# A change to a kernel

A Trainium2 kernel in Tile for eight cores. Each change is traced through the code before it is run; then its result is given, and at the end why.

## The inputs

From the reference program:

~~~python
D_MODEL = 1024
BATCH = 1
SEQ = 256
DEPTH = 1
ATTN_HEADS = 8
ATTN_WIDTH = D_MODEL // 2
ATTN_HEAD_DIM = ATTN_WIDTH // ATTN_HEADS
MLSTM_HEADS = 4
MLSTM_WIDTH = D_MODEL - ATTN_WIDTH
MLSTM_HEAD_DIM = MLSTM_WIDTH // MLSTM_HEADS
IN_COLS = 3 * ATTN_WIDTH + 2 * MLSTM_WIDTH
CONV_WIDTH = 4
MLSTM_CHUNK = 64
MOBA_BLOCK = 256
MOBA_TOPK = 3
MOBA_QCHUNK = 32
D_FF = ((8 * D_MODEL // 3 + 127) // 128) * 128
N_MOD = 9
EPS = 1e-6
kernel_name = 'hymba_moba_mlstm_macaron_adaln'
_first_inputs = setup_float32
_narrow_inputs = setup_float32
~~~

The reference program's inputs, by name, type and shape, before any split over the cores:

~~~text
x: bfloat16 [1, 256, 1024]
c: bfloat16 [1, 1024]
w_ada: bfloat16 [1, 1024, 9216]
b_ada: bfloat16 [1, 9216]
ffn1_norm: bfloat16 [1, 1024]
ffn1_w_gate: bfloat16 [1, 1024, 2816]
ffn1_w_up: bfloat16 [1, 1024, 2816]
ffn1_w_down: bfloat16 [1, 2816, 1024]
mix_norm: bfloat16 [1, 1024]
w_in: bfloat16 [1, 1024, 2560]
conv_w: bfloat16 [1, 4, 512]
conv_b: bfloat16 [1, 512]
w_q_m: bfloat16 [1, 4, 128, 128]
w_k_m: bfloat16 [1, 4, 128, 128]
w_v_m: bfloat16 [1, 4, 128, 128]
w_if: bfloat16 [1, 1536, 8]
b_if: bfloat16 [1, 8]
mlstm_norm: bfloat16 [1, 512]
mlstm_skip: bfloat16 [1, 512]
attn_norm: bfloat16 [1, 512]
w_out: bfloat16 [1, 1024, 1024]
ffn2_norm: bfloat16 [1, 1024]
ffn2_w_gate: bfloat16 [1, 1024, 2816]
ffn2_w_up: bfloat16 [1, 1024, 2816]
ffn2_w_down: bfloat16 [1, 2816, 1024]
final_norm: bfloat16 [1024]
~~~

## The kernel

This version passes the check below. Parts that the changes do not touch are left out, as marked.

~~~python
from concourse import bass, mybir
BF = mybir.dt.bfloat16
FH = mybir.dt.float16
F32 = mybir.dt.float32
I32 = mybir.dt.int32
AF = mybir.ActivationFunctionType
ALU = mybir.AluOpType
AX = mybir.AxisListType
ET = mybir.EngineType
ALL = ("core_a", "core_b", "hbm")
HEAD = ("core_a", "core_b")
EPS = 1e-6
def input_shard_spec():
    return {
        "c": (None, ALL),
        "w_ada": (None, ALL, None),
        "ffn1_w_gate": (None, None, ALL),
        "ffn1_w_up": (None, None, ALL),
        "ffn1_w_down": (None, ALL, None),
        "ffn2_w_gate": (None, None, ALL),
        "ffn2_w_up": (None, None, ALL),
        "ffn2_w_down": (None, ALL, None),
# ... lines 23 to 27 left out
        "w_if": (None, HEAD, None),
# ... lines 29 to 31 left out
def kernel(tc, ins, outs):
    nc = tc.nc
    G = [list(range(8))]
    V, S, PE, GP, SP = nc.vector, nc.scalar, nc.tensor, nc.gpsimd, nc.sync
    def after(dma, ev):
        tc.add_manual_dep(dma.ins, ev.ins.name, mybir.DependencyInfo(mybir.DependencyClass.Sync, mybir.DependencyReason.DATA), reason="load order")
# ... lines 38 to 40 left out
    ):
        def ps(name):
            return pa.tile([128, 512], F32, name=name, tag="a")
        def pst(name, dt=BF):
            return pa.tile([128, 1024], dt, name=name, tag="a")
        def T(name, shape, dt=F32):
            return sb.tile(list(shape), dt, name=name)
        ag1 = T("ag1", [128, 8, 16])
        ag2 = T("ag2", [128, 8, 8])
        ag3 = T("ag3", [128, 8, 16])
        ag4 = T("ag4", [128, 8, 32])
        r1 = [T(f"r1{h}", [128, 8, 128], BF) for h in "ab"]
        h2a = [T(f"h2{h}", [128, 8, 128], FH) for h in "ab"]
        gr = T("gr", [128, 8, 4])
        mixar = T("mixar", [64, 8, 32], BF)
        mixmr = T("mixmr", [128, 8, 32], BF)
        h3a = [T(f"h3{h}", [128, 8, 128], BF) for h in "ab"]
        r2 = [T(f"r2{h}", [128, 8, 128], BF) for h in "ab"]
        yall = [T(f"yall{h}", [32, 8, 512], BF) for h in "ab"]
        shared = [ag1, ag2, ag3, ag4, *r1, *h2a, gr, mixar, mixmr, *h3a, *r2, *yall]
        x_sb = T("x_sb", [128, 2, 1024], BF)
        ct = T("ct", [128, 1], BF)
        ada = T("ada", [128, 9216], BF)
        rows = T("rows", [104, 128], BF)
        wg1, wu1, wg2, wu2 = (T(n, [128, 8, 352], BF) for n in ("wg1", "wu1", "wg2", "wu2"))
        wd1, wd2 = (T(n, [128, 3, 1024], BF) for n in ("wd1", "wd2"))
        win = T("win", [128, 8, 448], BF)
        woa = T("woa", [64, 8, 1024], BF)
        wom = T("wom", [128, 4, 1024], BF)
        xown = T("xown", [32, 1024], BF)
        wqkv = T("wqkv", [128, 3, 128], BF)
        rows2 = T("rows2", [7, 128], BF)
        an_r = T("an_r", [8, 64], BF)
        wif = T("wif", [128, 3, 8], BF)
        bif = T("bif", [1, 8], BF)
        with (
            tc.collective(replica_groups=G, shared_outs=[t[:] for t in shared], sems=len(shared)) as cc,
            tc.manual_schedule(engines={ET.PE, ET.Activation, ET.DVE, ET.Pool, ET.SP}),
        ):
            sems = dict(zip([id(t) for t in shared], cc.sems))
            def exchange(dst, src, repeat=None, rearrange=None):
                kw = dict(repeat=repeat) if repeat else dict(rearrange=rearrange)
                s = sems[id(dst)]
                n = cc.remote_dma_broadcast_einops(dst[:], src, remote_sem=s, **kw)
                cc.wait_inc(s, n, acquire=[dst[:]])
            def allgather(dst, src):
                exchange(dst, src, repeat="R p f -> S p R f")
            def alltoall(dst, src):
                exchange(dst, src, rearrange="R p S f -> S p R f")
            x2d = ins["x"][0]
            wa = ins["w_ada"][0]
            def ld(dst, src, ev=None, eng=SP):
                d = eng.dma_start(out=dst, in_=src)
                if ev is not None:
                    after(d, ev)
                return d
            def kp(src):
                return src.rearrange("(k p) f -> p k f", p=128)
            def ld_ada(c0, c1, ev=None):
                ld(ada[:, c0 * 128:c1 * 128], wa[:, c0 * 128:c1 * 128], ev)
# ... lines 101 to 134 stand in the diff
                p = ps("warm")
# ... lines 136 to 148 stand in the diff
            def ada_piece(c0, c1, dst, nm, copy):
                p = ps(nm + "p")
                n = c1 - c0
                for j in range(n):
                    PE.matmul(p[:, j:j + 1], lhsT=ada[:, (c0 + j) * 128:(c0 + j + 1) * 128], rhs=ct[:], start=True, stop=True)
                snd = T(nm + "s", [128, n])
                e = copy(snd[:], p[:, 0:n])
                allgather(dst, snd[:])
                return e
            def ada_sum(c0, c1, src, nm):
                t = T(nm + "t", [128, c1 - c0])
                V.tensor_reduce(t[:], src[:].rearrange("p r c -> p c r"), axis=AX.X, op=ALU.add)
                V.tensor_tensor(mods[:, c0:c1], t[:], cons[:, c0:c1], ALU.add)
            def norm_scale(nm, sc_col, norm_col):
                t = T(nm, [128, 8])
                V.scalar_tensor_tensor(t[:], in0=mods[:, sc_col:sc_col + 8], scalar=1.0, in1=cons[:, norm_col:norm_col + 8], op0=ALU.add, op1=ALU.mult)
# ... lines 165 to 228 stand in the diff
                pd = {}
                def down(d, i):
                    f0, fs = FT[i]
                    if d not in pd:
                        pd[d] = ps(nm + "pd")
                    PE.matmul(pd[d][:, 0:256], lhsT=wd[0:fs, i, d * 128:(d + 1) * 128], rhs=act[0:fs, i, :], start=i == 0, stop=i == 2)
                for d in range(3):
                    down(d, 0)
                    down(d, 1)
                for d in range(3):
                    down(d, 2)
                ev = []
                for d in range(8):
                    if d >= 3:
                        for i in range(3):
                            down(d, i)
                    o = part[d // 4][:, :, (d % 4) * 32:(d % 4) * 32 + 32]
                    pv = pd[d][:, 0:256].rearrange("p (s t) -> p s t", s=8)
                    if d % 2:
                        e = V.tensor_scalar(o, pv, hg[:, d:d + 1], None, op0=ALU.mult)
                    else:
                        e = S.activation(o, pv, AF.Copy, scale=hg[:, d:d + 1])
# ... lines 251 to 256 stand in the diff
                for r in range(8):
                    PE.matmul(p[:, 0:128], lhsT=ident[:], rhs=recv[h][:, r, :], start=r == 0, stop=r == 7)
                return p
            def b3(ap):
                return ap.unsqueeze(2).to_broadcast([128, 4, 32])
            def r3(t):
                return t[:].unsqueeze(1).to_broadcast([128, 4, 32])
            def k3(ap):
                return ap.rearrange("p (k t) -> p k t", k=4)
            class Norm:
                def __init__(self, nm, A):
                    self.nm, self.A = nm, A
                    self.sq = T(nm + "sq", [128, 256], BF)
                    self.u = [T(f"{nm}u{h}", [128, 128]) for h in "ab"]
                    self.p = ps(nm + "ss")
                def half(self, x, h):
                    sl = slice(h * 128, h * 128 + 128)
                    S.activation(self.sq[:, sl], x[:, sl], AF.Square)
                    V.tensor_tensor(k3(self.u[h][:]), k3(x[:, sl]), b3(self.A[:, h * 4:h * 4 + 4]), ALU.mult)
                    for k in range(4 * h, 4 * h + 4):
                        PE.matmul(self.p[:, 0:32], lhsT=onesb[:], rhs=self.sq[:, k * 32:(k + 1) * 32], start=k == 0, stop=k == 7)
                def finish(self):
# ... lines 279 to 286 stand in the diff
                return e
            x0T = T("x0T", [128, 256])
            vec = T("vec", [128, 7])
            diag = T("diag", [128, 4, 128], BF)
            wT = T("wT", [128, 3, 128], BF)
            wif16 = T("wif16", [128, 3, 16], BF)
# ... lines 293 to 340 stand in the diff
            warm(16)
            def h2(k):
                return h2a[k // 4][:, :, (k % 4) * 32:(k % 4) * 32 + 32]
            def proj(p, c0, n):
                for k in range(8):
                    PE.matmul(p[0:n, 0:256], lhsT=win[:, k, c0:c0 + n], rhs=h2(k), start=k == 0, stop=k == 7)
# ... lines 347 to 366 stand in the diff
                PE.matmul(o, lhsT=xm[:, 4 + t * 128:132 + t * 128], rhs=wgate[:, 16:32], start=True, stop=False)
                PE.matmul(o, lhsT=onesb[0:1, :], rhs=b16[:], start=False, stop=False)
                PE.matmul(o, lhsT=xc[:, t * 128:(t + 1) * 128], rhs=wgate[:, 0:16], start=False, stop=True)
            gs = T("gs", [128, 8, 4])
            ev4 = V.tensor_copy(gs[:].rearrange("p s (t g) -> p t s g", t=2), p_g[:, 0:32].rearrange("p (t s g) -> p t s g", t=2, s=8))
# ... lines 372 to 390 stand in the diff
            for t in range(2):
                n = 128 * (t + 1)
                V.tensor_reduce(mx[:, t:t + 1], p_s[t][:, 0:n], axis=AX.X, op=ALU.max)
            V.tensor_scalar(mx[:], mx[:], -0.125, None, op0=ALU.mult)
# ... lines 395 to 525 stand in the diff
            V.tensor_scalar(g2p[:], mods[:, 40:48], 1.0, None, op0=ALU.add)
            for d in range(8):
                for r in range(4):
                    PE.matmul(p_w[d // 4][:, (d % 4) * 32:(d % 4) * 32 + 32], lhsT=wom[:, r, d * 128:(d + 1) * 128], rhs=mixmr[:, 2 * r, :], start=False, stop=d % 4 == 3 and r == 3, skip_group_check=True)
            x2 = T("x2", [128, 256])
            n3 = Norm("n3", A3)
            for h in range(2):
                sl = slice(h * 128, h * 128 + 128)
# ... lines 534 to 559 stand in the diff
~~~

## The check

Each version is built for the chip and then run in the instruction-level simulator with its race detector on. The run must end, and the outputs must be finite and agree with the reference within bounds. A version can fail by a data race, a semaphore race, a deadlock, NaN or inf, wrong values, a read of memory that it has not written, or a refusal by the build. The simulator fills memory that was never written with NaN and refuses most reads of bytes that still belong to an earlier tile. Tile gives a tile its slot at its first write; tiles of one tag take their slots in the order in which the code first writes them, while other ready work may be reordered; a deadlock over slots is found when the kernel is built.

## Change 1, to the kernel above

~~~diff
--- before.py
+++ after.py
@@ -101,34 +101,48 @@
             def ld_down(dst, src, ev=None):
                 ld(dst[:, 0:2, :], kp(src[0][0:256, :]), ev)
                 ld(dst[0:96, 2, :], src[0][256:352, :], ev)
+            S.preload_act_table_set("natural_log_exp_and_others")
+            ld_ada(0, 16)
+            ld(ct[:], ins["c"][0].rearrange("(p o) -> p o", o=1))
+            ld(rows[0:72, :], ins["b_ada"][0].rearrange("(r f) -> r f", f=128))
             ld(x_sb[:, 0, :], x2d[0:128, :])
             ld(x_sb[:, 1, :], x2d[128:256, :])
-            ld_ada(0, 16)
-            ld(ct[:], ins["c"][0].rearrange("(p o) -> p o", o=1), eng=S)
-            ld(rows[0:72, :], ins["b_ada"][0].rearrange("(r f) -> r f", f=128), eng=S)
             for i, n in enumerate(("ffn1_norm", "mix_norm", "ffn2_norm")):
-                ld(rows[72 + 8 * i:80 + 8 * i, :], ins[n][0].rearrange("(r f) -> r f", f=128), eng=S)
-            ld(rows[96:104, :], ins["final_norm"].rearrange("(r f) -> r f", f=128), eng=S)
-            ld(wg1[:], kp(ins["ffn1_w_gate"][0]))
-            S.preload_act_table_set("silu_and_others")
+                ld(rows[72 + 8 * i:80 + 8 * i, :], ins[n][0].rearrange("(r f) -> r f", f=128))
+            ld(rows[96:104, :], ins["final_norm"].rearrange("(r f) -> r f", f=128))
             ident = T("ident", [128, 128], BF)
             identh = T("identh", [128, 128], FH)
             identf = T("identf", [128, 128])
             onesb = T("onesb", [128, 128], BF)
-            onesf = T("onesf", [128, 128])
-            trif = T("trif", [128, 128])
+            onesf = T("onesf", [128, 256])
+            tri = T("tri", [128, 256])
+            ntri = T("ntri", [128, 256])
+            nones = T("nones", [1, 128])
             mask = T("mask", [128, 256], BF)
+            maskT = T("maskT", [128, 384], BF)
             xm = T("xm", [128, 260], FH)
+            vm = T("vm", [128, 2, 129], BF)
+            zrow = T("zrow", [1, 256])
+            epst = T("epst", [128, 1])
             dummy = T("dummy", [128, 256], BF)
+            V.memset(dummy[:], 0.0)
             GP.memset(ident[:], 0.0)
             GP.affine_select(ident[:], ident[:], pattern=[[1, 128]], compare_op=ALU.not_equal, fill=1.0, base=0, channel_multiplier=-1)
-            V.memset(dummy[:], 0.0)
+            V.memset(epst[:], EPS)
             V.memset(onesb[:], 1.0)
             V.memset(onesf[:], 1.0)
             V.memset(mask[:], 0.0)
+            V.memset(maskT[:], 0.0)
             V.memset(xm[:, 0:4], 0.0)
-            GP.affine_select(trif[:], onesf[:], pattern=[[1, 128]], compare_op=ALU.is_ge, fill=0.0, base=0, channel_multiplier=-1)
+            V.memset(vm[:, :, 128:129], 1.0)
+            V.memset(zrow[:], 0.0)
+            V.memset(nones[:], -1.0)
+            V.memset(ntri[:], -1.0)
+            GP.affine_select(tri[:], onesf[:], pattern=[[1, 256]], compare_op=ALU.is_ge, fill=0.0, base=0, channel_multiplier=-1)
+            GP.affine_select(ntri[:], ntri[:], pattern=[[1, 256]], compare_op=ALU.is_ge, fill=0.0, base=0, channel_multiplier=-1)
             GP.affine_select(mask[:, 128:256], mask[:, 128:256], pattern=[[-1, 128]], compare_op=ALU.is_ge, fill=-1e30, base=0, channel_multiplier=1)
+            GP.affine_select(maskT[:, 0:128], maskT[:, 0:128], pattern=[[1, 128]], compare_op=ALU.is_ge, fill=-1e30, base=0, channel_multiplier=-1)
+            GP.affine_select(maskT[:, 256:384], maskT[:, 256:384], pattern=[[1, 128]], compare_op=ALU.is_ge, fill=-1e30, base=0, channel_multiplier=-1)
             V.tensor_copy(identh[:], ident[:])
             V.tensor_copy(identf[:], ident[:])
             def warm(n):
@@ -136,13 +150,9 @@
                 for _ in range(n):
                     PE.matmul(p[:, 0:256], lhsT=dummy[:, 0:128], rhs=dummy[:], start=True, stop=True)
             def rsqrt(nm, src, scale, shape):
-                x, y, t = T(nm + "x", shape), T(nm + "y", shape), T(nm + "t", shape)
-                V.tensor_scalar(x[:], src, scale, EPS, op0=ALU.mult, op1=ALU.add)
-                V.tensor_scalar(y[:].bitcast(I32), x[:].bitcast(I32), -0.5, 1597463007.0, op0=ALU.mult, op1=ALU.add)
-                for _ in range(2):
-                    V.tensor_tensor(t[:], y[:], y[:], ALU.mult)
-                    V.scalar_tensor_tensor(t[:], in0=t[:], scalar=-0.5, in1=x[:], op0=ALU.mult, op1=ALU.mult)
-                    V.scalar_tensor_tensor(y[:], in0=t[:], scalar=1.5, in1=y[:], op0=ALU.add, op1=ALU.mult)
+                x, y = T(nm + "x", shape), T(nm + "y", shape)
+                S.activation(x[:], src, AF.Ln, scale=scale, bias=epst[0:shape[0], :])
+                S.activation(y[:], x[:], AF.Exp, scale=-0.5)
                 return y
             mods = T("mods", [128, 72])
             cons = T("cons", [128, 104])
@@ -165,64 +175,74 @@
                 return t
             ss = T("ss", [128, 2])
             junk = T("junk", [128, 2, 1024], BF)
-            S.activation(junk[:, 0, :], x_sb[:, 0, :], AF.Square, accum_out=ss[:, 0:1])
-            V.scalar_tensor_tensor(junk[:, 1, :], in0=x_sb[:, 1, :], scalar=1.0, in1=x_sb[:, 1, :], op0=ALU.mult, op1=ALU.mult, accum_out=ss[:, 1:2])
+            warm(10)
+            ev1 = ada_piece(0, 16, ag1, "ad1", V.tensor_copy)
+            V.scalar_tensor_tensor(junk[:, 0, :], in0=x_sb[:, 0, :], scalar=1.0, in1=x_sb[:, 0, :], op0=ALU.mult, op1=ALU.mult, accum_out=ss[:, 0:1])
+            S.activation(junk[:, 1, :], x_sb[:, 1, :], AF.Square, accum_out=ss[:, 1:2])
             rst = rsqrt("n1", ss[:], 1.0 / 1024, [128, 2])
-            warm(8)
-            ev1 = ada_piece(0, 16, ag1, "ad1", S.copy)
+            S.preload_act_table_set("silu_and_others")
+            ld(wg1[:, 0:4], kp(ins["ffn1_w_gate"][0])[:, 0:4], ev1)
+            ld(wg1[:, 4:8], kp(ins["ffn1_w_gate"][0])[:, 4:8], ev1)
+            ld(wu1[:], kp(ins["ffn1_w_up"][0]), ev1)
+            ld_ada(16, 24, ev1)
+            ld_down(wd1, ins["ffn1_w_down"], ev1)
+            warm(4)
             tpc = pst("consT")
             PE.transpose(tpc[:, 0:104], rows[:], ident[0:104, 0:104])
-            S.copy(cons[:], tpc[:, 0:104])
-            ld_ada(16, 24, ev1)
-            ld(wu1[:], kp(ins["ffn1_w_up"][0]), ev1)
-            ld_ada(24, 40, ev1)
-            ld_down(wd1, ins["ffn1_w_down"], ev1)
-            xn = T("xn", [128, 2, 1024], FH)
-            xT = [pst("xTa", FH), pst("xTb", FH)]
-            for t in range(2):
-                V.tensor_scalar(xn[:, t, :], x_sb[:, t, :], rst[:, t:t + 1], None, op0=ALU.mult)
-                for k in range(8):
-                    c0 = (k % 4) * 256 + t * 128
-                    PE.transpose(xT[k // 4][:, c0:c0 + 128], xn[:, t, k * 128:(k + 1) * 128], identh[:])
-            warm(14)
+            V.tensor_copy(cons[:], tpc[:, 0:104])
+            warm(6)
+            dg1 = T("dg1", [128, 2, 128], FH)
+            xT = [ps(f"xT{i}") for i in range(4)]
+            for t in range(2):
+                V.tensor_scalar(dg1[:, t, :], identh[:], rst[:, t:t + 1], None, op0=ALU.mult)
+            for k in range(8):
+                for t in range(2):
+                    c0 = (k % 2) * 256 + t * 128
+                    PE.matmul(xT[k // 2][:, c0:c0 + 128], lhsT=x_sb[:, t, k * 128:(k + 1) * 128], rhs=dg1[:, t, :], start=True, stop=True)
+            warm(4)
             pid = SP.partition_id()
             ld(xown[:], x2d[bass.ds(pid * 32, 32), :])
             wi = kp(ins["w_in"][0])
             for j, n in enumerate(("w_q_m", "w_k_m", "w_v_m")):
                 ld(wqkv[:, j, :], ins[n][0, 0])
+            ld(wif[:], ins["w_if"][0].rearrange("(w p) g -> p w g", p=128))
+            ld(bif[:], ins["b_if"][0:1, :])
             ld(rows2[0:4, :], ins["conv_w"][0])
             ld(rows2[4:5, :], ins["conv_b"][0:1, :])
             ld(rows2[5:6, :], ins["mlstm_skip"][0:1, :])
             ld(rows2[6:7, :], ins["mlstm_norm"][0:1, :])
             ld(an_r[:], ins["attn_norm"][0].rearrange("(r f) -> r f", f=64))
-            ld(wif[:], ins["w_if"][0].rearrange("(w p) g -> p w g", p=128))
-            ld(bif[:], ins["b_if"][0:1, :])
+            ld_ada(24, 40)
             ld(win[:, :, 0:128], wi[:, :, bass.ds(1536 + (pid // 2) * 128, 128)])
             ada_sum(0, 16, ag1, "ad1")
             A1 = norm_scale("A1", 8, 72)
             h1 = T("h1", [128, 8, 256], FH)
-            for k in range(8):
-                src = xT[k // 4][:, (k % 4) * 256:(k % 4) * 256 + 256]
-                if k % 2:
+            KORD = (0, 2, 1, 3, 4, 6, 5, 7)
+            for k in KORD:
+                src = xT[k // 2][:, (k % 2) * 256:(k % 2) * 256 + 256]
+                if k in (2, 3, 6, 7):
                     S.activation(h1[:, k, :], src, AF.Identity, scale=A1[:, k:k + 1], bias=mods[:, k:k + 1])
                 else:
                     V.tensor_scalar(h1[:, k, :], src, A1[:, k:k + 1], mods[:, k:k + 1], op0=ALU.mult, op1=ALU.add)
             FT = ((0, 128), (128, 128), (256, 96))
-            IDN = lambda ap: ap
-            def ffn(nm, rhs, wg, wu, wd, gcol, recv, mid=None, mid2=None):
+            def ffn(nm, rhs, kord, wg, wu, wd, gcol, recv, mid=None, mid2=None):
                 act = T(nm + "act", [128, 3, 256], BF)
                 sg = T(nm + "sg", [128, 3, 256])
+                pg = [ps(nm + "pg") for _ in FT]
                 for i, (f0, fs) in enumerate(FT):
-                    pg, pu = ps(nm + "pg"), ps(nm + "pu")
-                    for p, w in ((pg, wg), (pu, wu)):
-                        for k in range(8):
-                            PE.matmul(p[0:fs, 0:256], lhsT=w[:, k, f0:f0 + fs], rhs=rhs(k), start=k == 0, stop=k == 7)
-                    S.activation(sg[0:fs, i, :], pg[0:fs, 0:256], AF.Silu)
+                    for n, k in enumerate(kord):
+                        PE.matmul(pg[i][0:fs, 0:256], lhsT=wg[:, k, f0:f0 + fs], rhs=rhs(k), start=n == 0, stop=n == 7)
+                    S.activation(sg[0:fs, i, :], pg[i][0:fs, 0:256], AF.Silu)
+                S.preload_act_table_set("natural_log_exp_and_others")
+                for i, (f0, fs) in enumerate(FT):
+                    pu = ps(nm + "pu")
+                    for n, k in enumerate(kord):
+                        PE.matmul(pu[0:fs, 0:256], lhsT=wu[:, k, f0:f0 + fs], rhs=rhs(k), start=n == 0, stop=n == 7)
                     V.tensor_tensor(act[0:fs, i, :], sg[0:fs, i, :], pu[0:fs, 0:256], ALU.mult)
                     if i == 0 and mid:
                         mid()
-                if mid2:
-                    mid2()
+                if mid:
+                    ada_sum(16, 24, ag2, "ad2")
                 hg = T(nm + "hg", [128, 8])
                 V.tensor_scalar(hg[:], mods[:, gcol:gcol + 8], 1.0, 0.5, op0=ALU.add, op1=ALU.mult)
                 part = [T(f"{nm}part{h}", [128, 8, 128], BF) for h in "ab"]
@@ -251,6 +271,8 @@
                     if d % 4 == 3:
                         alltoall(recv[d // 4], part[d // 4][:])
                         ev.append(e)
+                    if d == 3 and mid2:
+                        mid2()
                 return ev
             def recv_sum(nm, recv, h):
                 p = ps(nm + "pr")
@@ -279,8 +301,10 @@
                     self.r = rsqrt(self.nm, self.p[:, 0:32], 1.0 / 1024, [128, 32])
             def norm_send(n, shcol, dst, dt):
                 n.finish()
+                S.preload_act_table_set("silu_and_others")
                 for h in range(2):
                     V.tensor_tensor(k3(n.u[h][:]), k3(n.u[h][:]), r3(n.r), ALU.mult)
+                for h in range(2):
                     o = T(f"{n.nm}h{h}", [128, 128], dt)
                     e = V.tensor_tensor(k3(o[:]), k3(n.u[h][:]), b3(mods[:, shcol + h * 4:shcol + h * 4 + 4]), ALU.add)
                     allgather(dst[h], o[:])
@@ -293,48 +317,52 @@
             b16 = T("b16", [1, 16], BF)
             wgate = T("wgate", [128, 32], BF)
             anT = T("anT", [64, 8])
-            def f1_mid():
-                ada_piece(16, 24, ag2, "ad2", S.copy)
-            def f1_mid2():
-                ada_sum(16, 24, ag2, "ad2")
-                ada_piece(24, 40, ag3, "ad3", S.copy)
-            ev2 = ffn("f1", lambda k: h1[:, k, :], wg1, wu1, wd1, 16, r1, f1_mid, f1_mid2)
-            for c0, n, off in ((128, 64, pid * 64), (192, 64, 1024 + pid * 64), (256, 64, 512 + pid * 64), (320, 128, 2048 + (pid // 2) * 128)):
-                ld(win[:, :, c0:c0 + n], wi[:, :, bass.ds(off, n)], ev2[1])
-            tp = pst("prep")
-            for k in range(8):
-                PE.transpose(tp[:, k * 32:(k + 1) * 32], xown[:, k * 128:(k + 1) * 128], ident[0:32, 0:32])
-            for j in range(3):
-                PE.transpose(tp[:, 256 + j * 128:384 + j * 128], wqkv[:, j, :], ident[:])
-            PE.transpose(tp[:, 640:647], rows2[:], ident[0:7, 0:7])
-            PE.transpose(tp[0:64, 648:656], an_r[:], ident[0:8, 0:8])
-            V.tensor_copy(x0T[:], tp[:, 0:256])
-            S.copy(wT[:].rearrange("p a b -> p (a b)"), tp[:, 256:640])
-            V.tensor_copy(vec[:], tp[:, 640:647])
-            V.tensor_copy(anT[:], tp[0:64, 648:656])
             w16 = wif16[:].rearrange("p w (h d g) -> p w h d g", h=4, d=2)
             wv8 = wif[:].rearrange("p w (g h) -> p w h g", g=2)
             bi16 = b16[:].rearrange("p (h d g) -> p h d g", h=4, d=2)
             bi8 = bif[:].rearrange("p (g h) -> p h g", g=2)
-            for d in range(2):
-                for w in range(3):
-                    V.tensor_copy(w16[:, w, :, d, :], wv8[:, w])
-                V.tensor_scalar(bi16[:, :, d, :], bi8, 0.25, None, op0=ALU.mult)
-            ada_sum(24, 40, ag3, "ad3")
-            A2 = norm_scale("A2", 32, 80)
+            def f1_mid():
+                ada_piece(16, 24, ag2, "ad2", S.copy)
+                for d in range(2):
+                    for w in range(3):
+                        V.tensor_copy(w16[:, w, :, d, :], wv8[:, w])
+                    V.tensor_scalar(bi16[:, :, d, :], bi8, 0.25, None, op0=ALU.mult)
+            def f1_mid2():
+                ada_piece(24, 40, ag3, "ad3", S.copy)
+            ev2 = ffn("f1", lambda k: h1[:, k, :], KORD, wg1, wu1, wd1, 16, r1, f1_mid, f1_mid2)
+            def ld_win(c0, n, off, ev):
+                ld(win[:, :, c0:c0 + n], wi[:, :, bass.ds(off, n)], ev)
+            ld_win(320, 128, 2048 + (pid // 2) * 128, ev2[1])
+            ld_win(128, 64, pid * 64, ev2[1])
+            tp = pst("prep")
+            for j in range(3):
+                PE.transpose(tp[:, 256 + j * 128:384 + j * 128], wqkv[:, j, :], ident[:])
+            for k in range(8):
+                PE.transpose(tp[:, k * 32:(k + 1) * 32], xown[:, k * 128:(k + 1) * 128], ident[0:32, 0:32])
+            PE.transpose(tp[:, 640:647], rows2[:], ident[0:7, 0:7])
+            PE.transpose(tp[0:64, 648:656], an_r[:], ident[0:8, 0:8])
+            S.copy(wT[:].rearrange("p a b -> p (a b)"), tp[:, 256:640])
+            V.tensor_copy(x0T[:], tp[:, 0:256])
+            V.tensor_copy(vec[:], tp[:, 640:647])
+            V.tensor_copy(anT[:], tp[0:64, 648:656])
+            x1 = T("x1", [128, 256])
+            A2 = T("A2", [128, 8])
+            n2 = Norm("n2", A2)
+            for h in range(2):
+                p = recv_sum("f1", r1, h)
+                V.tensor_tensor(x1[:, h * 128:h * 128 + 128], p[:, 0:128], x0T[:, h * 128:h * 128 + 128], ALU.add)
+                if h == 0:
+                    ada_sum(24, 40, ag3, "ad3")
+                    V.scalar_tensor_tensor(A2[:], in0=mods[:, 32:40], scalar=1.0, in1=cons[:, 80:88], op0=ALU.add, op1=ALU.mult)
+                n2.half(x1, h)
+            ev3 = norm_send(n2, 24, h2a, FH)
+            ld_win(192, 64, 1024 + pid * 64, ev3)
+            ld_win(256, 64, 512 + pid * 64, ev3)
+            ld_ada(40, 72, ev3)
             pw = ps("pwc")
             PE.matmul(pw[:, 0:16], lhsT=wT[:, 0, :], rhs=wif16[:, 0, :], start=True, stop=False)
             PE.matmul(pw[:, 0:16], lhsT=wT[:, 1, :], rhs=wif16[:, 1, :], start=False, stop=True)
             PE.matmul(pw[:, 16:32], lhsT=wT[:, 2, :], rhs=wif16[:, 2, :], start=True, stop=True)
-            warm(6)
-            x1 = T("x1", [128, 256])
-            n2 = Norm("n2", A2)
-            for h in range(2):
-                p = recv_sum("f1", r1, h)
-                V.tensor_tensor(x1[:, h * 128:h * 128 + 128], p[:, 0:128], x0T[:, h * 128:h * 128 + 128], ALU.add)
-                n2.half(x1, h)
-            ev3 = norm_send(n2, 24, h2a, FH)
-            ld_ada(40, 72, ev3)
             S.copy(wgate[:], pw[:, 0:32])
             for j in range(4):
                 V.tensor_scalar(diag[:, j, :], ident[:], vec[:, j:j + 1], None, op0=ALU.mult)
@@ -347,20 +375,20 @@
             p_x = ps("p_x")
             proj(p_x, 0, 128)
             V.tensor_copy(xm[:, 4:260], p_x[:, 0:256])
-            p_qv = ps("p_qv")
-            proj(p_qv, 128, 128)
-            qv = T("qv", [128, 256], BF)
-            S.copy(qv[:], p_qv[:, 0:256])
+            p_z = ps("p_z")
+            proj(p_z, 320, 128)
+            zs = T("zs", [128, 256])
+            S.activation(zs[:], p_z[:, 0:256], AF.Silu)
             p_c = ps("p_c")
             for j in range(4):
                 PE.matmul(p_c[:, 0:256], lhsT=diag[:, j, :], rhs=xm[:, 1 + j:257 + j], start=j == 0, stop=j == 3)
             xc = T("xc", [128, 256], BF)
             S.activation(xc[:], p_c[:, 0:256], AF.Silu, bias=vec[:, 4:5])
             S.preload_act_table_set("natural_log_exp_and_others")
-            p_k = ps("p_k")
-            proj(p_k, 256, 64)
-            kT = T("kT", [64, 256], BF)
-            V.tensor_copy(kT[:], p_k[0:64, 0:256])
+            p_qv = ps("p_qv")
+            proj(p_qv, 128, 128)
+            qv = T("qv", [128, 256], BF)
+            V.tensor_copy(qv[:], p_qv[:, 0:256])
             p_g = ps("p_g")
             for t in range(2):
                 o = p_g[:, t * 16:(t + 1) * 16]
@@ -372,19 +400,58 @@
             alltoall(gr, gs[:])
             ld(woa[:], ins["w_out"][0][0:512, :].rearrange("(r p) f -> p r f", p=64), ev4)
             ld(wom[:], kp(ins["w_out"][0][512:1024, :]), ev4)
-            ev_wo = ld(wg2[:], kp(ins["ffn2_w_gate"][0]), ev4)
             p_m = ps("p_m")
             PE.matmul(p_m[:, 0:256], lhsT=wqkv[:, 0, :], rhs=xc[:], start=True, stop=True)
             PE.matmul(p_m[:, 256:512], lhsT=wqkv[:, 1, :], rhs=xc[:], start=True, stop=True)
+            qm = T("qm", [128, 256], BF)
+            km = T("km", [128, 256], BF)
+            S.activation(km[:], p_m[:, 256:512], AF.Copy, scale=128.0 ** -0.5)
+            S.copy(qm[:], p_m[:, 0:256])
+            p_k = ps("p_k")
+            proj(p_k, 256, 64)
+            kT = T("kT", [64, 256], BF)
+            V.tensor_copy(kT[:], p_k[0:64, 0:256])
+            p_vm = ps("p_vm")
+            for t in range(2):
+                PE.matmul(p_vm[:, t * 128:(t + 1) * 128], lhsT=xm[:, 4 + t * 128:132 + t * 128], rhs=wqkv[:, 2, :], start=True, stop=True)
+            S.copy(vm[:, :, 0:128], p_vm[:, 0:256].rearrange("p (a b) -> p a b", a=2))
+            p_ms = ps("p_ms")
+            PE.matmul(p_ms[:, 0:256], lhsT=km[:, 0:128], rhs=qm[:], start=True, stop=True)
+            PE.matmul(p_ms[:, 256:384], lhsT=km[:, 128:256], rhs=qm[:, 128:256], start=True, stop=True)
+            p_W = ps("p_W")
+            PE.matmul(p_W[:, 0:384], lhsT=ident[:], rhs=maskT[:], start=True, stop=False, skip_group_check=True)
             p_s = [ps("p_s0"), ps("p_s1")]
             for t in range(2):
                 n = 128 * (t + 1)
                 PE.matmul(p_s[t][:, 0:n], lhsT=ident[:], rhs=mask[:, 256 - n:256], start=True, stop=False)
                 PE.matmul(p_s[t][:, 0:n], lhsT=qv[0:64, t * 128:(t + 1) * 128], rhs=kT[:, 0:n], start=False, stop=True)
-            qm = T("qm", [128, 256], BF)
-            km = T("km", [128, 256], BF)
-            S.activation(km[:], p_m[:, 256:512], AF.Copy, scale=128.0 ** -0.5)
-            V.tensor_copy(qm[:], p_m[:, 0:256])
+            tv = pst("vT")
+            for t in range(2):
+                PE.transpose(tv[:, t * 64:(t + 1) * 64], qv[64:128, t * 128:(t + 1) * 128], ident[64:128, 64:128])
+            v = T("v", [128, 2, 64], BF)
+            S.copy(v[:].rearrange("p a b -> p (a b)"), tv[:, 0:128])
+            g4 = T("g4", [128, 2, 2])
+            mn, ab, el, acol = (T(n, [128, 2]) for n in ("mn", "ab", "el", "acol"))
+            V.tensor_reduce(g4[:].rearrange("p a b -> p (a b)"), gr[:].rearrange("p (r d) f -> p d f r", d=2)[:, 0], axis=AX.X, op=ALU.add)
+            fcol, icol = g4[:, :, 1], g4[:, :, 0]
+            S.activation(ab[:], fcol, AF.Abs)
+            S.activation(el[:], ab[:], AF.Exp, scale=-1.0)
+            S.activation(el[:], el[:], AF.Ln, bias=1.0)
+            V.tensor_scalar(mn[:], fcol, 0.0, None, op0=ALU.min)
+            p_r = ps("p_r")
+            p_F = ps("p_F")
+            def row(lhsT, rhs, start, stop):
+                PE.matmul(p_r[0:1, 0:256], lhsT=lhsT[:, 0:1], rhs=rhs[:, 0:256], start=start, stop=False, skip_group_check=True)
+                PE.matmul(p_r[0:1, 128:256], lhsT=lhsT[:, 1:2], rhs=rhs[:, 0:128], start=False, stop=stop, skip_group_check=True)
+            def col(m, rhs, start, stop):
+                PE.matmul(p_F[:, 0:2], lhsT=m[:, 0:128], rhs=rhs[:], start=start, stop=False, skip_group_check=True)
+                PE.matmul(p_F[:, 1:2], lhsT=m[:, 128:256], rhs=rhs[:, 0:1], start=False, stop=stop, skip_group_check=True)
+            row(mn, ntri, True, False)
+            for t in range(2):
+                PE.matmul(p_r[0:1, t * 128:t * 128 + 128], lhsT=g4[:, t, 0:1], rhs=identf[:], start=False, stop=False, skip_group_check=True)
+            col(tri, mn, True, False)
+            row(el, tri, False, True)
+            col(ntri, el, False, True)
             mx = T("mx", [128, 2])
             rsum = T("rsum", [128, 2])
             prob = T("prob", [128, 2, 256], BF)
@@ -395,131 +462,87 @@
             for t in range(2):
                 n = 128 * (t + 1)
                 S.activation(prob[:, t, 0:n], p_s[t][:, 0:n], AF.Exp, scale=0.125, bias=mx[:, t:t + 1], accum_out=rsum[:, t:t + 1])
-            p_vm = ps("p_vm")
-            for t in range(2):
-                PE.matmul(p_vm[:, t * 128:(t + 1) * 128], lhsT=xm[:, 4 + t * 128:132 + t * 128], rhs=wqkv[:, 2, :], start=True, stop=True)
-            tv = pst("vT")
-            for t in range(2):
-                PE.transpose(tv[:, t * 64:(t + 1) * 64], qv[64:128, t * 128:(t + 1) * 128], ident[64:128, 64:128])
-            g4 = T("g4", [128, 2, 2])
-            mn, na, el, lf, acol, rm, nM, emt = (T(n, [128, 2]) for n in ("mn", "na", "el", "lf", "acol", "rm", "nM", "emt"))
-            V.tensor_reduce(g4[:].rearrange("p a b -> p (a b)"), gr[:].rearrange("p (r d) f -> p d f r", d=2)[:, 0], axis=AX.X, op=ALU.add)
-            fcol, icol = g4[:, :, 1], g4[:, :, 0]
-            V.tensor_scalar(mn[:], fcol, 0.0, None, op0=ALU.min)
-            V.scalar_tensor_tensor(na[:], in0=mn[:], scalar=2.0, in1=fcol, op0=ALU.mult, op1=ALU.subtract)
-            S.activation(el[:], na[:], AF.Exp)
-            S.activation(el[:], el[:], AF.Ln, bias=1.0)
-            V.tensor_tensor(lf[:], mn[:], el[:], ALU.subtract)
-            vm = T("vm", [128, 2, 128], BF)
-            v = T("v", [128, 2, 64], BF)
-            S.copy(v[:].rearrange("p a b -> p (a b)"), tv[:, 0:128])
-            S.copy(vm[:].rearrange("p a b -> p (a b)"), p_vm[:, 0:256])
+            mrow = T("mrow", [1, 256])
+            V.tensor_tensor_scan(mrow[:], p_r[0:1, 0:256], zrow[:], 0.0, ALU.max, ALU.max)
+            V.tensor_tensor(acol[:], icol, p_F[:, 0:2], ALU.subtract)
+            PE.matmul(p_W[:, 0:256], lhsT=nones[:], rhs=mrow[:], start=False, stop=False, skip_group_check=True)
+            PE.matmul(p_W[:, 256:384], lhsT=nones[:], rhs=mrow[:, 128:256], start=False, stop=True, skip_group_check=True)
+            for t in range(2):
+                PE.matmul(p_F[:, t:t + 1], lhsT=mrow[:, t * 128:t * 128 + 128], rhs=onesf[0:1, 0:1], start=False, stop=True, skip_group_check=True)
+            W = T("W", [128, 384])
+            em2 = T("em2", [128, 2])
+            S.activation(W[:, 0:256], p_W[:, 0:256], AF.Exp, bias=acol[:, 0:1])
+            S.activation(W[:, 256:384], p_W[:, 256:384], AF.Exp, bias=acol[:, 1:2])
+            S.activation(em2[:], p_F[:, 0:2], AF.Exp, scale=-2.0)
             V.reciprocal(rsum[:], rsum[:])
             for t in range(2):
                 n = 128 * (t + 1)
                 V.tensor_scalar(prob[:, t, 0:n], prob[:, t, 0:n], rsum[:, t:t + 1], None, op0=ALU.mult)
-            p_F = ps("p_F")
-            PE.matmul(p_F[:, 0:2], lhsT=trif[:], rhs=lf[:], start=True, stop=False)
-            PE.matmul(p_F[:, 1:2], lhsT=onesf[:], rhs=lf[:, 0:1], start=False, stop=True)
-            V.tensor_tensor(acol[:], icol, p_F[:, 0:2], ALU.subtract)
-            dga = T("dga", [128, 256])
-            for t in range(2):
-                V.tensor_scalar(dga[:, t * 128:(t + 1) * 128], identf[:], acol[:, t:t + 1], None, op0=ALU.mult)
-            p_ms = ps("p_ms")
-            PE.matmul(p_ms[:, 0:128], lhsT=qm[:, 0:128], rhs=km[:, 0:128], start=True, stop=True)
-            PE.matmul(p_ms[:, 128:384], lhsT=qm[:, 128:256], rhs=km[:], start=True, stop=True)
             tpp = pst("probT")
             PE.transpose(tpp[:, 0:128], prob[:, 0, 0:128], ident[:])
             PE.transpose(tpp[:, 128:256], prob[:, 1, 0:128], ident[:])
             PE.transpose(tpp[:, 256:384], prob[:, 1, 128:256], ident[:])
+            ada_piece(40, 72, ag4, "ad4", S.copy)
+            sT = T("sT", [128, 384], BF)
+            V.tensor_tensor(sT[:, 0:256], p_ms[:, 0:256], W[:, 0:256], ALU.mult)
+            V.tensor_tensor(sT[:, 256:384], p_ms[:, 256:384], W[:, 256:384], ALU.mult)
             prT = T("prT", [128, 384], BF)
             S.copy(prT[:], tpp[:, 0:384])
-            p_A = [ps("p_A0"), ps("p_A1")]
-            for t in range(2):
-                n = 128 * (t + 1)
-                PE.matmul(p_A[t][:, 0:n], lhsT=ident[:], rhs=mask[:, 256 - n:256], start=True, stop=False)
-                PE.matmul(p_A[t][:, 0:n], lhsT=onesf[:], rhs=dga[:, 0:n], start=False, stop=True)
+            p_n = [ps("p_n0"), ps("p_n1")]
+            PE.matmul(p_n[0][:, 0:129], lhsT=sT[:, 0:128], rhs=vm[:, 0, :], start=True, stop=True)
+            PE.matmul(p_n[1][:, 0:129], lhsT=sT[:, 128:256], rhs=vm[:, 0, :], start=True, stop=False)
+            PE.matmul(p_n[1][:, 0:129], lhsT=sT[:, 256:384], rhs=vm[:, 1, :], start=False, stop=True)
             p_o = ps("p_o")
             PE.matmul(p_o[0:64, 0:256], lhsT=v[:, 0, :], rhs=prT[:, 0:256], start=True, stop=False)
             PE.matmul(p_o[0:64, 128:256], lhsT=v[:, 1, :], rhs=prT[:, 256:384], start=False, stop=True)
-            for t in range(2):
-                V.tensor_reduce(rm[:, t:t + 1], p_A[t][:, 0:128 * (t + 1)], axis=AX.X, op=ALU.max)
-            V.tensor_scalar(nM[:], rm[:], -1.0, 0.0, op0=ALU.mult, op1=ALU.min)
-            V.tensor_tensor(rm[:], nM[:], p_F[:, 0:2], ALU.subtract)
-            W = T("W", [128, 384])
-            for t in range(2):
-                S.activation(W[:, t * 128:t * 128 + 128 * (t + 1)], p_A[t][:, 0:128 * (t + 1)], AF.Exp, bias=nM[:, t:t + 1])
-            S.activation(emt[:], rm[:], AF.Exp)
-            S.preload_act_table_set("silu_and_others")
+            st6, mv, d2, den = T("st6", [128, 2, 6]), T("mv", [128, 2, 2]), T("d2", [128, 2]), T("den", [128, 2])
+            for t in range(2):
+                V.bn_stats(st6[:, t, :], p_n[t][:, 0:128])
+                V.tensor_copy(den[:, t:t + 1], p_n[t][:, 128:129])
+                V.bn_aggr(mv[:, t, :], st6[:, t, :])
+            V.tensor_tensor(d2[:], den[:], den[:], ALU.mult)
+            V.tensor_tensor(d2[:], d2[:], em2[:], ALU.max)
+            V.scalar_tensor_tensor(d2[:], in0=d2[:], scalar=EPS, in1=mv[:, :, 1], op0=ALU.mult, op1=ALU.add)
+            lnl, rl = T("lnl", [128, 2]), T("rl", [128, 2])
+            S.activation(lnl[:], d2[:], AF.Ln)
+            S.activation(rl[:], lnl[:], AF.Exp, scale=-0.5)
+            numc = T("numc", [128, 128], BF)
+            V.tensor_scalar(numc[:], p_n[1][:, 0:128], mv[:, 1, 0:1], None, op0=ALU.subtract)
+            hn = T("hn", [128, 2, 128], BF)
+            V.tensor_scalar(hn[:, 0, :], p_n[0][:, 0:128], mv[:, 0, 0:1], rl[:, 0:1], op0=ALU.subtract, op1=ALU.mult)
+            S.activation(hn[:, 1, :], numc[:], AF.Copy, scale=rl[:, 1:2])
             mixa = T("mixa", [64, 256], BF)
-            S.copy(mixa[:], p_o[0:64, 0:256])
+            ev6 = S.copy(mixa[:], p_o[0:64, 0:256])
             alltoall(mixar, mixa[:].rearrange("p (s t) -> p s t", s=8))
-            p_z = ps("p_z")
-            proj(p_z, 320, 128)
-            sW = T("sW", [128, 384], BF)
-            den = T("den", [128, 2])
-            for t in range(2):
-                sl = slice(t * 128, t * 128 + 128 * (t + 1))
-                V.scalar_tensor_tensor(sW[:, sl], in0=p_ms[:, sl], scalar=1.0, in1=W[:, sl], op0=ALU.mult, op1=ALU.mult, accum_out=den[:, t:t + 1])
-            tps = pst("sWT")
-            for j in range(3):
-                PE.transpose(tps[:, j * 128:(j + 1) * 128], sW[:, j * 128:(j + 1) * 128], ident[:])
-            sT = T("sT", [128, 384], BF)
-            S.copy(sT[:], tps[:, 0:384])
-            dn, t1 = T("dn", [128, 2]), T("t1", [128, 2])
-            V.scalar_tensor_tensor(dn[:], in0=den[:], scalar=-1.0, in1=emt[:], op0=ALU.mult, op1=ALU.max)
-            V.tensor_tensor(dn[:], dn[:], den[:], ALU.max)
-            V.reciprocal(dn[:], dn[:])
-            V.tensor_tensor(t1[:], dn[:], dn[:], ALU.mult)
-            zs, zn = T("zs", [128, 256]), T("zn", [128, 256])
-            S.activation(zs[:], p_z[:, 0:256], AF.Silu)
-            p_n = [ps("p_n0"), ps("p_n1")]
-            st6, mv = T("st6", [128, 2, 6]), T("mv", [128, 2, 2])
-            for t in range(2):
-                PE.matmul(p_n[t][:, 0:128], lhsT=sT[:, t * 128:(t + 1) * 128], rhs=vm[:, 0, :], start=True, stop=t == 0)
-                if t:
-                    PE.matmul(p_n[t][:, 0:128], lhsT=sT[:, 256:384], rhs=vm[:, 1, :], start=False, stop=True)
-                V.bn_stats(st6[:, t, :], p_n[t][:, 0:128])
-                V.bn_aggr(mv[:, t, :], st6[:, t, :])
+            ld(wg2[:], kp(ins["ffn2_w_gate"][0]), ev6)
+            zn = T("zn", [128, 256])
+            V.scalar_tensor_tensor(zn[:], in0=xc[:], scalar=vec[:, 5:6], in1=zs[:], op0=ALU.mult, op1=ALU.mult)
+            V.tensor_scalar(zs[:], zs[:], vec[:, 6:7], None, op0=ALU.mult)
+            tpn = [pst("hnT0"), pst("hnT1")]
+            om = T("om", [128, 256])
+            mixm = T("mixm", [128, 256], BF)
+            for t in range(2):
+                sl = slice(t * 128, t * 128 + 128)
+                PE.transpose(tpn[t][:, 0:128], hn[:, t, :], ident[:])
+                V.tensor_tensor(om[:, sl], tpn[t][:, 0:128], zs[:, sl], ALU.mult)
+                ev5 = V.tensor_tensor(mixm[:, sl], om[:, sl], zn[:, sl], ALU.add)
+            alltoall(mixmr, mixm[:].rearrange("p (s t) -> p s t", s=8))
+            ld(wu2[:], kp(ins["ffn2_w_up"][0]), ev5)
             sqa = T("sqa", [64, 256], BF)
             s3 = sqa[:].rearrange("p (r t) -> p r t", r=8)
             S.activation(s3, mixar[:], AF.Square)
             p_a = ps("p_a")
             for r in range(8):
                 PE.matmul(p_a[0:64, 0:32], lhsT=onesb[0:64, 0:64], rhs=sqa[:, r * 32:(r + 1) * 32], start=r == 0, stop=r == 7)
-            V.tensor_tensor(t1[:], t1[:], mv[:, :, 1], ALU.mult)
-            rl = rsqrt("ln", t1[:], 1.0, [128, 2])
-            V.tensor_tensor(rl[:], rl[:], dn[:], ALU.mult)
-            hn = T("hn", [128, 2, 128], BF)
-            tpn = pst("hnT")
-            for t in range(2):
-                V.tensor_scalar(hn[:, t, :], p_n[t][:, 0:128], mv[:, t, 0:1], rl[:, t:t + 1], op0=ALU.subtract, op1=ALU.mult)
-                PE.transpose(tpn[:, t * 128:(t + 1) * 128], hn[:, t, :], ident[:])
-            V.tensor_scalar(zn[:], xc[:], vec[:, 5:6], None, op0=ALU.mult)
-            om = T("om", [128, 256])
-            mixm = T("mixm", [128, 256], BF)
-            V.scalar_tensor_tensor(om[:], in0=tpn[:, 0:256], scalar=vec[:, 6:7], in1=zn[:], op0=ALU.mult, op1=ALU.add)
-            ev5 = V.tensor_tensor(mixm[:], om[:], zs[:], ALU.mult)
-            alltoall(mixmr, mixm[:].rearrange("p (s t) -> p s t", s=8))
-            ld(wu2[:], kp(ins["ffn2_w_up"][0]), ev5)
-            ld_down(wd2, ins["ffn2_w_down"], ev5)
-            ra = rsqrt("na", p_a[0:64, 0:32], 1.0 / 512, [64, 32]) if False else None
-            xa, ya, ta = T("nax", [64, 32]), T("nay", [64, 32]), T("nat", [64, 32])
-            V.tensor_scalar(xa[:], p_a[0:64, 0:32], 1.0 / 512, EPS, op0=ALU.mult, op1=ALU.add)
-            V.tensor_scalar(ya[:].bitcast(I32), xa[:].bitcast(I32), -0.5, 1597463007.0, op0=ALU.mult, op1=ALU.add)
-            for _ in range(2):
-                V.tensor_tensor(ta[:], ya[:], ya[:], ALU.mult)
-                V.scalar_tensor_tensor(ta[:], in0=ta[:], scalar=-0.5, in1=xa[:], op0=ALU.mult, op1=ALU.mult)
-                V.scalar_tensor_tensor(ya[:], in0=ta[:], scalar=1.5, in1=ya[:], op0=ALU.add, op1=ALU.mult)
+            ra = rsqrt("na", p_a[0:64, 0:32], 1.0 / 512, [64, 32])
             oan = T("oan", [64, 8, 32])
             oab = T("oab", [64, 8, 32], BF)
             V.tensor_tensor(oan[:], mixar[:], anT[:].unsqueeze(2).to_broadcast([64, 8, 32]), ALU.mult)
-            V.tensor_tensor(oab[:], oan[:], ya[:].unsqueeze(1).to_broadcast([64, 8, 32]), ALU.mult)
+            V.tensor_tensor(oab[:], oan[:], ra[:].unsqueeze(1).to_broadcast([64, 8, 32]), ALU.mult)
             p_w = [ps("p_w0"), ps("p_w1")]
             for d in range(8):
                 for r in range(8):
                     PE.matmul(p_w[d // 4][:, (d % 4) * 32:(d % 4) * 32 + 32], lhsT=woa[:, r, d * 128:(d + 1) * 128], rhs=oab[:, r, :], start=d % 4 == 0 and r == 0, stop=False, skip_group_check=True)
-            ada_piece(40, 72, ag4, "ad4", S.copy)
             ada_sum(40, 72, ag4, "ad4")
             A3 = norm_scale("A3", 56, 88)
             g2p = T("g2p", [128, 8])
@@ -534,26 +557,32 @@
                 V.tensor_tensor(k3(x2[:, sl]), k3(p_w[h][:, 0:128]), b3(g2p[:, h * 4:h * 4 + 4]), ALU.mult)
                 V.tensor_tensor(x2[:, sl], x2[:, sl], x1[:, sl], ALU.add)
                 n3.half(x2, h)
-            norm_send(n3, 48, h3a, BF)
+            ev7 = norm_send(n3, 48, h3a, BF)
+            ld_down(wd2, ins["ffn2_w_down"], ev7)
             warm(24)
-            ffn("f2", lambda k: h3a[k // 4][:, :, (k % 4) * 32:(k % 4) * 32 + 32], wg2, wu2, wd2, 64, r2)
+            ffn("f2", lambda k: h3a[k // 4][:, :, (k % 4) * 32:(k % 4) * 32 + 32], range(8), wg2, wu2, wd2, 64, r2)
             x3 = T("x3", [128, 256])
-            nf = Norm("nf", cons[:, 96:104])
+            sq = T("sq", [128, 256], BF)
+            u = T("u", [128, 256], BF)
+            p_t = ps("p_t")
+            tp = [pst("yTa"), pst("yTb")]
             warm(12)
             for h in range(2):
+                sl = slice(h * 128, h * 128 + 128)
                 p = recv_sum("f2", r2, h)
-                V.tensor_tensor(x3[:, h * 128:h * 128 + 128], p[:, 0:128], x2[:, h * 128:h * 128 + 128], ALU.add)
-                nf.half(x3, h)
-            nf.finish()
-            y = T("y", [128, 256], BF)
-            for h in range(2):
-                V.tensor_tensor(k3(y[:, h * 128:h * 128 + 128]), k3(nf.u[h][:]), r3(nf.r), ALU.mult)
-                tp = pst("yT")
+                V.tensor_tensor(x3[:, sl], p[:, 0:128], x2[:, sl], ALU.add)
+                S.activation(sq[:, sl], x3[:, sl], AF.Square)
+                V.tensor_tensor(k3(u[:, sl]), k3(x3[:, sl]), b3(cons[:, 96 + 4 * h:100 + 4 * h]), ALU.mult)
+                for k in range(4 * h, 4 * h + 4):
+                    PE.matmul(p_t[0:32, 0:1], lhsT=sq[:, k * 32:(k + 1) * 32], rhs=onesb[:, 0:1], start=k == 0, stop=k == 7)
                 for k in range(4):
                     kk = h * 4 + k
-                    PE.transpose(tp[0:32, k * 128:(k + 1) * 128], y[:, kk * 32:(kk + 1) * 32], ident[:])
-                yt = T(f"yt{h}", [32, 512], BF)
-                S.copy(yt[:], tp[0:32, 0:512])
-                allgather(yall[h], yt[:])
+                    PE.transpose(tp[h][0:32, k * 128:(k + 1) * 128], u[:, kk * 32:(kk + 1) * 32], ident[:])
+            rf = rsqrt("nf", p_t[0:32, 0:1], 1.0 / 1024, [32, 1])
+            yt = [T(f"yt{h}", [32, 512], BF) for h in range(2)]
+            V.tensor_scalar(yt[0][:], tp[0][0:32, 0:512], rf[:, 0:1], None, op0=ALU.mult)
+            S.activation(yt[1][:], tp[1][0:32, 0:512], AF.Copy, scale=rf[:, 0:1])
+            for h in range(2):
+                allgather(yall[h], yt[h][:])
             for h in range(2):
                 SP.dma_start(out=outs[0][0][:, h * 512:(h + 1) * 512].rearrange("(r p) f -> p r f", p=32), in_=yall[h][:])
~~~

### Trace

1. Hunks in order.
 - Setup: DMAs go to SP, new constants `tri`, `ntri`, `nones`, `maskT`, `zrow`, `epst`; `vm` becomes [128,2,129] with a ones column.
 - `rsqrt` becomes Ln then Exp on ScalarE.
 - The first transpose becomes a matmul by `dg1` into four banks `xT0..3`.
 - `ffn` runs all gate tiles first and takes `kord`; `mid2` moves after d == 3.
 - Preparation, `A2` and window loads are reordered.
 - The mLSTM gate matrix is built transposed (`p_r`, `p_F`, `p_W`), with a new normaliser.
 - `ada_piece(40, 72, …)` and the weight loads move.
 - The final norm uses one scalar per token.

2. Setup: who writes each constant? `V.memset(epst[:], EPS)` precedes the first `rsqrt`; `onesf` and `ntri` are filled before their selects; `tri` is written whole from `onesf`. `rows` receives 0:72, three times 8, then 96:104, so all 104 rows of the transpose have a writer. `trif`, `dga` and `IDN` lose their printed uses together with their definitions.

3. Is `rsqrt` legal at every shape? `bias=epst[0:shape[0], :]` gives 128, 128, 64 and 32 partitions for `n1`, the norms, `na` and `nf`. Each source (`ss`, `p`, `p_a[0:64]`, `p_t[0:32]`) has the same partition count. Ln(scale·s + EPS), then Exp(-0.5·) is the reciprocal root, and the argument is positive. A wrong table would give garbage by the Trainium skill's activation page, but the compiler's pass loads one before each activation that needs it; the preloads affect timing.

4. First transpose: for k=0, t=0, the output is `xT[0][:,0:128]`; for k=1, t=1, `xT[0][:,384:512]`; for k=7, t=1, `xT[3][:,384:512]`. Each is sum over s of x[s,d]·dg1[s,t] = x[t,d]·rst[t]. Does repeated `start=True` in one bank harm? It clears bits and not data (Trainium skill, PSUM), and no later matmul accumulates there. h1 reads `xT[k // 2]` at column (k % 2)·256, and ACT takes 2,3,6,7: whole banks, one engine each.

5. `ffn`: could slots lock? The line giving the pool's `bufs` is left out; a PSUM partition has eight banks. Four xT tiles, three pg and one pu make eight. The xT readers precede Silu on ACT and the multiply on DVE and, of the exchanges, need only `ag1`, so they release. Later each pu is read by DVE before the next matters. `start=n == 0, stop=n == 7` over KORD covers all eight k, and range(8) does too.

 `ada_sum(16, 24)` stands before `hg` reads `mods[:, 16:24]`. For f2, `mid` is None and mods 64:72 come from `ada_sum(40, 72)`.

6. `f1_mid` writes `wif16` and `b16` from `wif` and `bif`; their loads are earlier on SP. `w16` is bound before the call. `f1_mid2` sends columns 24:40, loaded without an event earlier. `A2` is made before `Norm` but written at h == 0 ahead of `n2.half(x1, h)`; both halves find it whole.

 `win` columns 0:128, 320:448, 128:192, 192:256 and 256:320 all get a load. Does any load wait for something behind it? ev1, ev2[1], ev3, ev4, ev5, ev6 and ev7 are all produced by instructions above the load.

7. Cumulative sums. `tri[p,j]` is 1 when j ≥ p, and columns 128:256 are all ones. `col`: column 0 is a prefix of tile 0; column 1 is a prefix of tile 1 plus `m[:,128:256]` times tile 0. With mn by `tri` and el by `ntri`, p_F = F, where lf = mn − el and el = ln(1+exp(−|f|)). `row`: −cum(mn) + i + cum(el) = i − F over 256 columns. One start in each bank, so later matmuls add or set disjointly: the first covers 0:256 of `p_r` and 0:2 of `p_F`.

8. Is the scan legal? It has one PSUM input and `zrow` in SBUF, both on partition 0. max and max with initial 0 give running max(0, a), matching the old `min(-rm, 0)`. 

 Then `p_W[:,0:256]` gets −m_t, and 256:384 gets −m for t in 128..255. maskT keeps t ≥ s at 0:128, zeros at 128:256, and the diagonal at 256:384. Exp with bias a_s gives exp(a_s − m_t), at most about 1, and 0 where masked. The mask's 0·(−1e30) products are finite.

9. Does the `p_F` update spoil acol? `V.tensor_tensor(acol[:], icol, p_F…)` precedes the `mrow` matmuls in code, and Tile orders the read before the write. The bits are set, so these add: p_F = F + M. em2 = exp(−2(F+M)); since M ≥ i − F, F+M ≥ i, and no overflow grows with sequence length.

10. p_ms is [s,t] with km as lhsT; sT = p_ms·W fits as lhsT for `vm`. p_n[1] adds both s tiles. Column 128 is the sum of weights because `V.memset(vm[:, :, 128:129], 1.0)` is not overwritten by the copy to 0:128.

 Is (num−mean)/sqrt(var + EPS·max(den², em2)) the old result? Dividing num by dn and normalising with EPS gives exactly that. The new den sums bf16 weights: a rounding change only.

11. Slots there: at probT, p_ms, p_W, p_s0, p_s1, vT, p_r, p_F and tpp are eight. vT is already released by ACT's copy, before ACT's later work. By p_n, p_s is freed by the exponentials that prob depended on, and p_r by the scan. DVE order mx, scan, acol, reciprocal, and ACT order prob, W, em2, never need a later instruction of each other; no cycle appears.

12. Output gate: zn = xc·skip·zs is formed before `zs` is scaled by vec 6; om + zn = (hn·norm + xc·skip)·silu(z). VectorE takes at most one PSUM input in each.

13. Tail: p_t[0:32, 0:1] sums eight blocks, giving one sum per token on partitions 0..31; tp[h] holds tokens on partitions 0..31, so `rf[:, 0:1]` scales rows correctly. u in bf16 rounds before scaling, harmlessly. Seven tiles or fewer are live.

14. SBUF: about 9 KiB of constants enters and 4 KiB of xn, dga, sW and scratch leaves; the printed large tiles come to about 129 KiB, so a shortage is unlikely. Exchanges keep their own semaphore per destination, and every core issues them in the same new order; the wait machinery is the same code.

15. No fault was met. The riskiest new access is the accumulation into `p_F` after its read. It is closed by `acol` reading first and by `start=False` on set bits. Residual risk lies in builder checks and numerical bounds. The forecast is a pass.

Verdict before the run: it passes the check (chance of passing: 83 in 100).

### Result

The version passed the check.

## Why change 1 passed

A near version read memory that it had not written, or went out of bounds:

~~~text
concourse.bass_interp.WorkerFailure: Worker process crashed during simulation: 1 (exit code 1), 2 (exit code 1), 3 (exit code 1), 4 (exit code 1), 5 (exit code 1), 6 (exit code 1), 7 (exit code 1), 8 (exit code 1)
Worker 1 raised RuntimeError: Attempt to read data for sbuf tensor mods_194 (id: 57) accessed memory that's uninitialized
(The other workers' errors are in this exception's `raised`, and on stderr.)
~~~

From that version to this one:

~~~diff
--- before.py
+++ after.py
@@ -242,4 +242,6 @@
                     if i == 0 and mid:
                         mid()
+                if mid:
+                    ada_sum(16, 24, ag2, "ad2")
                 hg = T(nm + "hg", [128, 8])
                 V.tensor_scalar(hg[:], mods[:, gcol:gcol + 8], 1.0, 0.5, op0=ALU.add, op1=ALU.mult)
~~~

The weakest place is the FFN 1 gate. `hg` is computed from `mods[:, gcol:gcol + 8]`, and the call `ffn("f1", …, 16, r1, f1_mid, f1_mid2)` makes that `mods[:, 16:24]`.

Before the change, `f1_mid2` wrote those columns with `ada_sum(16, 24, ag2, "ad2")`, and `mid2()` ran ahead of `hg`. The change moves `mid2()` to `if d == 3 and mid2:`, after `hg`, and leaves it only `ada_piece(24, 40, …)`. The sum must therefore stand elsewhere, ahead of `hg`.

It does: `if mid:` followed by `ada_sum(16, 24, ag2, "ad2")` comes right before `hg`. `mid()` sent the piece at `i == 0`, and `wait_inc` with `acquire=` makes the read of `ag2` wait for the peers' pushes.

The near version lacks only those two lines and stopped on `mods_194` as "uninitialized". The message does not name the reader. It is `hg`, since all code after `mods` is made is printed: no other printed `ada_sum` writes columns 16 to 23, and no other printed line reads them. For FFN 2, `mid` is None and columns 64:72 come from `ada_sum(40, 72, …)`, traced earlier.

The deciding rule comes from the check and the message: the simulator refuses most reads of never-written memory, and this one of `mods` among them. A wait orders writes that exist; it cannot supply one that is missing.

On a chip. No chip run of this version is shown, and a pass in the simulator leaves that open.

The trace in hindsight. The forecast was right. Step 5 decided it with "`ada_sum(16, 24)` stands before `hg` reads `mods[:, 16:24]`"; the near version shows that this very line was needed, though step 15 ranked `p_F` as the riskiest place.

Step 14 is false in two counts. "about 9 KiB of constants enters": `tri`, `ntri`, `nones`, `maskT`, `zrow`, `epst` and the growth of `onesf` add 4868 bytes per partition. "4 KiB of xn, dga, sW and scratch leaves": `xn` 4096, `dga` 1024 and `sW` 768 already make 5888 bytes.

Steps 5 and 11 counted eight slots without the left-out `bufs` line. The pass settles slots, space and numerical bounds for the simulator.

To carry over. When a change moves or trims a callback passed into a shared function, list every column that the callback used to write and find, for each caller, the write that now stands before the first read of those columns.
